# A change to a kernel

A Trainium2 kernel in raw Bass for eight cores. Each change is traced through the code before it is run; then its result is given, and at the end why.

## The inputs

From the reference program:

~~~python
D_MODEL = 1024
BATCH = 8
SEQ = 2048
DEPTH = 1
MLA_HEADS = 8
Q_LORA_RANK = 384
KV_LORA_RANK = 128
QK_NOPE_DIM = 64
QK_ROPE_DIM = 32
V_HEAD_DIM = 64
QK_HEAD_DIM = QK_NOPE_DIM + QK_ROPE_DIM
MLA_WIDTH = MLA_HEADS * V_HEAD_DIM
Q_BLOCK = 128
ROPE_THETA = 10000.0
SGU_GROUPS = 8
SGU_GROUP_DIM = 64
SGU_WIDTH = SGU_GROUPS * SGU_GROUP_DIM
CHUNK = 128
RMS_EPS = 1e-6
LN_EPS = 1e-5
DN_ALPHA = (2.0 * DEPTH) ** 0.25
DN_BETA = (8.0 * DEPTH) ** -0.25
IN_SPLITS = (Q_LORA_RANK, KV_LORA_RANK, QK_ROPE_DIM, MLA_WIDTH,
             SGU_WIDTH, SGU_WIDTH, SGU_WIDTH, D_MODEL, D_MODEL)
IN_WIDTH = sum(IN_SPLITS)
def setup_inputs(seed: int = 0) -> dict:
    key = jax.random.key(seed)
    ks = jax.random.split(key, 17)
    nrm = jax.random.normal
    f32 = jnp.float32
    x = nrm(ks[0], (BATCH, SEQ, D_MODEL), f32)
    offset = jax.random.randint(ks[1], (BATCH, 1), 0, 4096, dtype=jnp.int32)
    positions = (offset + jnp.arange(SEQ, dtype=jnp.int32)[None, :]).astype(jnp.int32)
    w_in = nrm(ks[2], (DEPTH, D_MODEL, IN_WIDTH), f32) * D_MODEL ** -0.5
    b_in = 0.02 * nrm(ks[3], (DEPTH, IN_WIDTH), f32)
    g_q = 1.0 + 0.02 * nrm(ks[4], (DEPTH, Q_LORA_RANK), f32)
    w_uq = nrm(ks[5], (DEPTH, Q_LORA_RANK, MLA_HEADS, QK_HEAD_DIM), f32) * Q_LORA_RANK ** -0.5
    g_kv = 1.0 + 0.02 * nrm(ks[6], (DEPTH, KV_LORA_RANK), f32)
    w_ukv = nrm(ks[7], (DEPTH, KV_LORA_RANK, MLA_HEADS, QK_NOPE_DIM + V_HEAD_DIM), f32) * KV_LORA_RANK ** -0.5
    w_oa = nrm(ks[8], (DEPTH, MLA_WIDTH, D_MODEL), f32) * (MLA_WIDTH ** -0.5 * DN_BETA)
    sgu_ln_g = 1.0 + 0.02 * nrm(ks[9], (DEPTH, SGU_WIDTH), f32)
    sgu_ln_b = 0.02 * nrm(ks[10], (DEPTH, SGU_WIDTH), f32)
    w_s = nrm(ks[11], (DEPTH, SGU_GROUPS, CHUNK, CHUNK), f32) * CHUNK ** -0.5
    b_s = 1.0 + 0.02 * nrm(ks[12], (DEPTH, SGU_GROUPS, CHUNK), f32)
    w_ob = nrm(ks[13], (DEPTH, SGU_WIDTH, D_MODEL), f32) * (SGU_WIDTH ** -0.5 * DN_BETA)
    w_out = nrm(ks[14], (DEPTH, D_MODEL, D_MODEL), f32) * (D_MODEL ** -0.5 * DN_BETA)
    ln_g = 1.0 + 0.02 * nrm(ks[15], (DEPTH, D_MODEL), f32)
    ln_b = 0.02 * nrm(ks[16], (DEPTH, D_MODEL), f32)
    return {"x": x, "positions": positions, "w_in": w_in, "b_in": b_in,
            "g_q": g_q, "w_uq": w_uq, "g_kv": g_kv, "w_ukv": w_ukv, "w_oa": w_oa,
            "sgu_ln_g": sgu_ln_g, "sgu_ln_b": sgu_ln_b, "w_s": w_s, "b_s": b_s,
            "w_ob": w_ob, "w_out": w_out, "ln_g": ln_g, "ln_b": ln_b}
~~~

## The kernel

This version passes the check below. Parts that the changes do not touch are left out, as marked.

~~~python
import math
import numpy as np
import concourse.bass as bass
import concourse.mybir as mybir
from concourse.bass_utils import run_bass_kernel_spmd
from contextlib import ExitStack
F32 = mybir.dt.float32
BF16 = mybir.dt.bfloat16
I32 = mybir.dt.int32
AF = mybir.ActivationFunctionType
ALU = mybir.AluOpType
X = mybir.AxisListType.X
S_ = 2048
D_ = 1024
NT = 4
TC = 512
ALPHA = 2.0 ** 0.25
QSCALE = 96.0 ** -0.5
RMS_EPS = 1e-6
LN_EPS = 1e-5
PI = math.pi
C1 = 6.28125
# ... lines 23 to 31 stand in the diff
    def __init__(self, e):
        self.e = e
        self.at = {}
    def wait_ge(self, sem, value):
# ... lines 36 to 78 stand in the diff
    return plan
def build():
    nc = bass.Bass("TRN2", target_bir_lowering=False)
    def din(name, shape, dt=F32):
        return nc.dram_tensor(name, shape, dt, kind="ExternalInput").ap()
# ... lines 84 to 99 left out
    with ExitStack() as st:
        def sb(name, shape, dt):
            return st.enter_context(nc.sbuf_tensor(name, shape, dt))
        def sem(name):
            return st.enter_context(nc.semaphore(name))
# ... lines 105 to 111 stand in the diff
        wbf = sb("wbf", [128, NRING * 1024], BF16)
# ... lines 113 to 120 stand in the diff
        col = sb("col", [128, 304], F32)
# ... lines 122 to 129 stand in the diff
        qTf = qT[:, :, :].rearrange("p a b -> p (a b)")
        tmpf = tmp[:, :].bitcast(F32)
        early = [wst[0][:, :], wst[1][:, :]] + [t_[:, 4 * k:4 * k + 4, 1536:2048].bitcast(F32)
                                                for t_ in (kT, qT) for k in range(2)]
# ... lines 134 to 140 stand in the diff
        wkv = YB[:, 4608:5632]
        wq = YB[:, 5632:7936].rearrange("p (c n) -> p c n", c=3)
        wV = YB[:, 0:4096].rearrange("p (c n) -> p c n", c=8)
        bvb = YB[:, 4096:5120].bitcast(F32)
        ybT = YB[:, :].rearrange("p (c n) -> p c n", c=4)
        cqn = [tmp[:, i * 1536:(i + 1) * 1536].rearrange("p (c n) -> p c n", c=3) for i in range(2)]
        ckvn = [tmp[:, 3072 + i * 512:3584 + i * 512] for i in range(2)]
        ang = [tmpf[:, 2048 + i * 512:2560 + i * 512] for i in range(3)]
# ... lines 149 to 158 stand in the diff
        rp = [Rw[:, k, :] for k in range(4)]
        vn = ZA[:, 0:4096].bitcast(BF16).rearrange("k (t f) -> k t f", t=16)
        vt = [ZA[:, 4096 + i * 512:4608 + i * 512] for i in range(4)]
        za = ZA[:, :].rearrange("p (c n) -> p c n", c=4)
        tabK = wbf[64:128, 0:4096].bitcast(F32)
# ... lines 164 to 170 stand in the diff
        TA = [Vp[:, i * 2048:i * 2048 + 1024].bitcast(F32) for i in range(3)]
        TB = [Vp[:, i * 2048 + 1024:i * 2048 + 2048].bitcast(F32) for i in range(3)]
        lnG, lnB = Vp[:, 6144:8192].bitcast(F32), Vp[:, 8192:10240].bitcast(F32)
# ... lines 174 to 177 left out
        def ts(tc):
            return slice(tc * TC, (tc + 1) * TC)
        def ya(p, c):
            at = p * 2048 + c * 512
            return ZA[:, at:at + 256].bitcast(BF16)
# ... lines 183 to 209 stand in the diff
        def piece(src, n, dst, inner):
            pieces.append((src, n, dst, inner))
            return len(pieces)
# ... lines 213 to 225 left out
        NE = len(pieces)
        for k in range(4):
            v_in = piece(w_v[k], 1024, wV[:, 2 * k:2 * k + 2, :], 512)
        g_in = [0] * 36
        def group(i):
# ... lines 231 to 240 left out
        def stage(i):
            return i % NEARLY if i < NE else (i - NE) % 2
        def uses(i):
            return sum(1 for k in range(i + 1) if stage(k) == stage(i))
# ... lines 245 to 260 stand in the diff
                w.wait_ge(p_u if i % 2 else p_zb, 4 * (i // 2) + 4)
            elif i < 12:
                w.wait_ge(p_za, 4 * (i - 8) + 4)
# ... lines 264 to 273 stand in the diff
        def sync(e):
            w = Waits(e)
            def load(i):
                src, n, dst, inner = pieces[i]
                w.wait_ge(g_cast, before(i) + 1)
                if stage(i) >= 2:
                    e.dma_start(out=early[stage(i)][:, 0:n // 256, :],
                                in_=src.rearrange("p (a b) -> p a b", b=256)).then_inc(d_st[stage(i)], 16)
                else:
                    e.dma_start(out=early[stage(i)][:, 0:n], in_=src).then_inc(d_st[stage(i)], 16)
# ... lines 284 to 304 left out
            w.wait_ge(p_ex, 32)
            e.dma_start(out=bvb, in_=b_v.partition_broadcast(128)).then_inc(d_bv, 16)
# ... lines 307 to 315 stand in the diff
                e.dma_start(out=xrow[t % 4], in_=x[t * 128:(t + 1) * 128, :]).then_inc(d_x[t % 4], 16)
            for t in range(4):
                load_rows(t)
            for t in range(16):
# ... lines 320 to 322 left out
                if t < 15:
                    w.wait_ge(g_o, t + 1)
# ... lines 325 to 329 left out
        def pool(e):
            w = Waits(e)
            def cast(i):
# ... lines 333 to 339 left out
                else:
# ... lines 341 to 346 left out
                    e.tensor_copy(out=dst, in_=s_).then_inc(g_cast, 1)
            def cast_group(i):
                if i >= NRING:
                    group_done(w, i - NRING)
                cast(g_in[i] - 1)
            e.memset(onesb[:], 1.0).then_inc(g_const, 1)
            e.memset(onesf[:], 1.0).then_inc(g_const, 1)
            e.memset(nhalf[:], -0.5).then_inc(g_const, 1)
            e.memset(epsq[:], RMS_EPS).then_inc(g_const, 1)
            for i in range(kv_in + 4):
# ... lines 357 to 364 stand in the diff
                w.wait_ge(v_kpe, 2 * tc + 2)
                e.tensor_tensor(out=kpeb[:, ts(tc)], in0=kt1, in1=kt2, op=ALU.add).then_inc(g_kpe, 1)
            def query_rope(tc):
                w.wait_ge(d_rot, 32 * tc)
                w.wait_ge(v_qx, 4 * tc + 3)
                e.tensor_tensor(out=xr[0], in0=rp[0], in1=rp[1], op=ALU.subtract).then_inc(g_rot, 1)
                w.wait_ge(v_qx, 4 * tc + 4)
                e.tensor_tensor(out=xr[1], in0=rp[2], in1=rp[3], op=ALU.add).then_inc(g_rot, 1)
# ... lines 373 to 396 left out
            for t in range(16):
# ... lines 398 to 404 left out
                e.tensor_scalar(out=rs, in0=mv[:, 1:2], scalar1=LN_EPS, scalar2=None, op0=ALU.add).then_inc(g_rs, 1)
                w.wait_ge(g_rs, 2 * t + 1)
                e.tensor_tensor(out=rs, in0=rs, in1=nhalf[:, 0:1], op=ALU.pow).then_inc(g_rs, 1)
            for p in range(4):
                for tc in range(NT):
                    n = 4 * p + tc
                    w.wait_ge(a_zb, n + 1)
                    w.wait_ge(a_u, n + 1)
# ... lines 413 to 442 stand in the diff
                for r_ in range(2):
                    if 17 + 3 * m + r_ < 36:
                        cast_group(17 + 3 * m + r_)
# ... lines 446 to 465 left out
        def tensor(e):
# ... lines 467 to 601 left out
            for p in range(4):
                w.wait_ge(g_cast, g_in[8 + p])
                for tc in range(NT):
                    n = 4 * p + tc
                    w.wait_ge(a_za, n - 3)
                    project(ring(8 + p), tc, ps[:, n % 4, :]).then_inc(p_za, 1)
            w.wait_ge(v_mix, 16)
# ... lines 609 to 661 stand in the diff
                for tc in range(NT):
                    it = 4 * m + tc
                    b = 4 * (it % 2)
                    w.wait_ge(g_cast, g_in[12 + 3 * m])
                    w.wait_ge(a_m, 2 * (it - 2) + 1)
                    project(ring(12 + 3 * m), tc, ps[:, b, :]).then_inc(p_ga, 1)
                    w.wait_ge(g_cast, g_in[13 + 3 * m])
                    w.wait_ge(a_m, 2 * (it - 2) + 2)
# ... lines 670 to 676 stand in the diff
                    w.wait_ge(v_yb, 16)
                    w.wait_ge(v_m, 2 * (it - 2) + 2)
                    for p in range(4):
                        i = e.matmul(ps[:, b + 3, :], lhsT=wab[:, 4 + p, :], rhs=ybT[:, p, ts(tc)], start=p == 0, stop=p == 3)
                    i.then_inc(p_ab, 1)
            w.wait_ge(g_cast, o_in[7])
            w.wait_ge(a_m, 64)
            w.wait_ge(v_m, 64)
            for t in range(16):
                w.wait_ge(g_add, 28 + t // 4 + 1)
# ... lines 687 to 692 left out
                i.then_inc(p_o, 1)
        def scalar(e):
            w = Waits(e)
# ... lines 696 to 702 stand in the diff
            def spread_out(k):
                w.wait_ge(p_tab, k + 1)
                dst = (cosT, sinT, tabK)[k // 4][:, ts(k % 4)]
                first = 64 if k >= 8 else 0
                e.activation(out=dst, in_=ps[first:128, 4 + k % 4, :], func=AF.Copy, scale=1.0).then_inc(a_tab, 1)
            for tc in range(NT):
                for g in range(4):
                    n = 4 * tc + g
                    w.wait_ge(p_lat, n + 1)
                    w.wait_ge(v_cn, 4 * tc)
                    w.wait_ge(g_rot, 2 * (tc - 1))
                    e.activation(out=Rw[:, g, :], in_=ps[:, g, :], func=AF.Identity, bias=bm[:, g:g + 1],
                                 scale=1.0).then_inc(a_lat, 1)
                    w.wait_ge(p_sq, 4 * (tc - 1) + g + 1)
                    e.activation(out=SQ[:, g, :], in_=ps[:, g, :], func=AF.Square, bias=bm[:, g:g + 1],
                                 scale=1.0).then_inc(a_lat, 1)
# ... lines 719 to 721 left out
                for k in range(2):
                    w.wait_ge(p_sq, 4 * tc + 3 + k)
                    e.activation(out=SQ[:, k, :], in_=ps[:, 4 + k, :], func=AF.Ln, bias=epsq[:, 0:1],
                                 scale=(1.0 / 384, 1.0 / 128)[k]).then_inc(a_r, 1)
                for k in (1, 0):
                    w.wait_ge(a_r, 4 * tc + 2)
                    e.activation(out=SQ[:, k, :], in_=SQ[:, k, :], func=AF.Exp, scale=-0.5).then_inc(a_r, 1)
                def query_out(qc):
                    w.wait_ge(g_cast, NE if qc == 3 else 0)
                    for i, row in ((2, 0), (3, 0), (4, 0), (4, 1), (5, 0), (5, 1)):
                        w.wait_ge(p_q, 6 * qc + i + 1)
                        e.activation(out=qT[0:64, 2 * (i - 2) + row, ts(qc)],
                                     in_=ps[64 * row:64 * row + 64, QBANK[i], :], func=AF.Copy, scale=1.0).then_inc(a_qn, 1)
                if tc >= 1:
                    query_out(tc - 1)
                w.wait_ge(g_cast, NE if tc == 3 else 0)
# ... lines 738 to 750 stand in the diff
                    t = s_
                    w.wait_ge(v_v1, t + 1)
                    e.activation(out=vt[t % 4], in_=vt[t % 4], func=AF.Gelu_apprx_tanh).then_inc(a_v, 1)
                if s_ >= 3:
# ... lines 755 to 757 left out
                    e.activation(out=vn[:, t, :], in_=vt[t % 4], func=AF.Identity, bias=nmr, scale=rs).then_inc(a_nv, 1)
            for p in range(4):
                for tc in range(NT):
# ... lines 761 to 763 left out
                    e.activation(out=zb[tc], in_=ps[:, n % 3, :], func=AF.Silu, bias=bm[:, 12 + p:13 + p],
                                 scale=1.0).then_inc(a_zb, 1)
                for tc in range(NT):
                    n = 4 * p + tc
                    w.wait_ge(p_u, n + 1)
                    w.wait_ge(v_yb, n - 1)
                    e.activation(out=ub[n % 2], in_=ps[:, 3 + n % 3, :], func=AF.Gelu_apprx_tanh, bias=bm[:, 8 + p:9 + p],
                                 scale=1.0).then_inc(a_u, 1)
            for p in range(4):
                for tc in range(NT):
                    n = 4 * p + tc
                    w.wait_ge(p_za, n + 1)
# ... lines 776 to 803 stand in the diff
                w.wait_ge(g_add, it - 2)
                w.wait_ge(p_ga, it + 1)
                e.activation(out=TA[it % 3], in_=ps[:, b, :], func=AF.Tanh, bias=bmh[:, 16 + m:17 + m],
                             scale=0.5).then_inc(a_m, 1)
                w.wait_ge(p_gb, it + 1)
                e.activation(out=TB[it % 3], in_=ps[:, b + 1, :], func=AF.Tanh, bias=bmh[:, 24 + m:25 + m],
                             scale=0.5).then_inc(a_m, 1)
            for t in range(17):
                if t < 16:
# ... lines 813 to 815 left out
                    e.activation(out=junk, in_=rr[t % NR], func=AF.Square, bias=mean, scale=1.0,
                                 accum_out=ssq).then_inc(a_sq, 1)
                if t >= 1:
                    mean, ssq, rf, nmr, sm = rstat[(t - 1) % NR]
                    w.wait_ge(v_nmr, t)
                    w.wait_ge(g_rf, 2 * t)
                    w.wait_ge(a_sq, t)
                    e.activation(out=rr[(t - 1) % NR], in_=rr[(t - 1) % NR], func=AF.Identity, bias=nmr,
                                 scale=rf).then_inc(a_o, 1)
        def vector(e):
            w = Waits(e)
            n = 0
# ... lines 828 to 840 stand in the diff
                    n = step(e.tensor_scalar(out=A0, in0=A0, scalar1=PI / 2, scalar2=None, op0=ALU.add))
                w.wait_ge(v_rope, n)
                n = step(e.tensor_scalar(out=K0, in0=A0, scalar1=1.0 / (2 * PI), scalar2=ROUND, op0=ALU.mult, op1=ALU.add))
                w.wait_ge(v_rope, n)
                n = step(e.tensor_scalar(out=K0, in0=K0, scalar1=ROUND, scalar2=None, op0=ALU.subtract))
                w.wait_ge(v_rope, n)
                n = step(e.scalar_tensor_tensor(out=ang[1 + k], in0=K0, scalar=-C1, in1=A0, op0=ALU.mult, op1=ALU.add))
                w.wait_ge(v_rope, n)
                n = step(e.scalar_tensor_tensor(out=ang[1 + k], in0=K0, scalar=-C2, in1=ang[1 + k], op0=ALU.mult,
                                                op1=ALU.add))
                w.wait_ge(v_rope, n)
                n = step(e.tensor_scalar(out=K0, in0=ang[1 + k], scalar1=1.0 / (2 * PI), scalar2=ROUND, op0=ALU.mult,
                                         op1=ALU.add))
                w.wait_ge(v_rope, n)
                n = step(e.tensor_scalar(out=K0, in0=K0, scalar1=ROUND, scalar2=None, op0=ALU.subtract))
# ... lines 856 to 862 stand in the diff
                first = 64 if k >= 8 else 0
                e.tensor_copy(out=dst, in_=ps[first:128, 4 + k % 4, :]).then_inc(v_tab, 1)
            def query_rope(tc):
                w.wait_ge(v_cn, 4 * min(tc + 1, 3) + 4)
                w.wait_ge(a_tab, 6)
                w.wait_ge(v_tab, 6)
                w.wait_ge(g_rot, 2 * tc)
# ... lines 870 to 873 left out
                w.wait_ge(g_cast, NE if tc == 3 else 0)
                for i in range(2):
                    w.wait_ge(p_q, 6 * tc + 2 + i + 1)
                    e.tensor_copy(out=qT[0:64, 2 * i + 1, ts(tc)], in_=ps[64:128, QBANK[2 + i], :]).then_inc(v_qn, 1)
            for tc in range(NT):
# ... lines 879 to 881 left out
                e.scalar_tensor_tensor(out=ckvn[tc % 2], in0=Rw[:, 3, :], scalar=gkv, in1=SQ[:, 1, :],
                                       op0=ALU.mult, op1=ALU.mult).then_inc(v_cn, 1)
# ... lines 884 to 890 stand in the diff
                w.wait_ge(v_tab, 6)
                w.wait_ge(g_kpe, tc)
                e.scalar_tensor_tensor(out=kt1, in0=ps[0:32, 6, :], scalar=bk[0:32, :], in1=tabK[0:32, ts(tc)],
# ... lines 894 to 913 stand in the diff
            for g in range(8):
                p = g // 2
                rows = slice((g % 2) * 64, (g % 2) * 64 + 64)
                e.scalar_tensor_tensor(out=bias2[rows, p, :], in0=ps[rows, g // 4, (g % 4) * 128:(g % 4 + 1) * 128],
                                       scalar=sg_b[rows, p:p + 1], in1=bias2[rows, p, :], op0=ALU.mult,
                                       op1=ALU.add).then_inc(v_b2, 1)
            w.wait_ge(d_bv, 16)
            w.wait_ge(g_rot, 8)
# ... lines 922 to 945 left out
            w.wait_ge(v_b2, 8)
            for p in range(4):
                for tc in range(NT):
                    n = 4 * p + tc
                    w.wait_ge(p_mix, n + 1)
                    w.wait_ge(v_yb, n)
                    e.scalar_tensor_tensor(out=mt.rearrange("f (k t) -> f k t", k=4),
                                           in0=ps[:, 6 + tc % 2, :].rearrange("f (k t) -> f k t", k=4), scalar=sg_g[:, p:p + 1],
                                           in1=bias2[:, p:p + 1, :].broadcast_to([128, 4, 128]), op0=ALU.mult,
                                           op1=ALU.add).then_inc(v_mix, 1)
# ... lines 956 to 982 stand in the diff
                w.wait_ge(a_m, 2 * it + 2)
                e.scalar_tensor_tensor(out=TA[it % 3], in0=TA[it % 3], scalar=1.0, in1=ps[:, b + 2, :], op0=ALU.add,
                                       op1=ALU.mult).then_inc(v_m, 1)
                e.scalar_tensor_tensor(out=TB[it % 3], in0=TB[it % 3], scalar=1.0, in1=ps[:, b + 3, :], op0=ALU.add,
                                       op1=ALU.mult).then_inc(v_m, 1)
            for t in range(18):
                if t < 16:
                    mean, ssq, rf, nmr, sm = rstat[t % NR]
                    b = 2 * (t % 4)
                    w.wait_ge(p_o, t + 1)
# ... lines 993 to 1029 left out
def _prep(x, positions, w_in, b_in, g_q, w_uq, g_kv, w_ukv, w_oa, sgu_ln_g, sgu_ln_b, w_s, b_s,
# ... lines 1031 to 1034 left out
    cols = np.r_[0:512, 544:1568, 2080:4640]
# ... lines 1036 to 1045 left out
        for at in (12, 8):
# ... lines 1047 to 1115 left out
~~~

## The check

Each version is built for the chip and then run in the instruction-level simulator with its race detector on. The run must end, and the outputs must be finite and agree with the reference within bounds. A version can fail by a data race, a semaphore race, a deadlock, NaN or inf, wrong values, a read of memory that it has not written, or a refusal by the build. The simulator fills memory that was never written with NaN and refuses most reads of bytes that still belong to an earlier tile.

## Change 1, to the kernel above

~~~diff
--- before.py
+++ after.py
@@ -23,9 +23,9 @@
 C2 = 2.0 * math.pi - 6.28125
 ROUND = 1.5 * 2.0 ** 23
 NEG = -1.0e30
-LAG = 3
-AHEAD = 2
-NP = 5
+LAGP = (5, 4, 3, 3)
+NBANK = 6
+NTR = 12
 NEARLY = 6
 NRING = 5
 class Waits:
@@ -36,43 +36,25 @@
         if value > self.at.get(sem.name, 0):
             self.at[sem.name] = value
             self.e.wait_ge(sem, value)
-UNITS = [(c, h) for c in range(NT) for h in range(8)]
-def unit_groups(c):
-    return [(i, s, 512) for s in range(c) for i in range(2)] + [(0, c, 256), (1, c, 512)]
+ITEMS = [(c, p, t, hh) for c in (3, 2, 1, 0) for p in range(4) for t in range(4 * c, 4 * c + 4) for hh in range(2)]
+def widths(c, t):
+    return [512] * c + [128 * (t % 4 + 1)]
 def attention_plan():
     plan = []
-    count = {"slot": 0, "group": 0}
     pending = []
-    def sweep(u, k):
-        plan.append(("max", u, k, count["group"]))
-        count["group"] += 1
-    def row(u):
-        plan.append(("row", u, count["group"]))
-        count["group"] += 1
+    seg = 0
     def values():
-        u, j, slot = pending.pop(0)
-        plan.append(("pv", u, j, slot))
-        if j == 4 * UNITS[u][0] + 3:
-            plan.append(("norm", u))
-    for u in range(AHEAD):
-        for k in range(len(unit_groups(UNITS[u][0]))):
-            sweep(u, k)
-    row(0)
-    for u, (c, h) in enumerate(UNITS):
-        n = 4 * c + 4
-        ahead = u + AHEAD
-        todo = len(unit_groups(UNITS[ahead][0])) if ahead < len(UNITS) else 0
-        done = 0
-        for j in range(n):
-            plan.append(("s", u, j, count["slot"]))
-            pending.append((u, j, count["slot"]))
-            count["slot"] += 1
-            if j == n // 2 and u + 1 < len(UNITS):
-                row(u + 1)
-            while done < todo * (j + 1) // n:
-                sweep(ahead, done)
-                done += 1
-            if len(pending) > LAG:
+        q = pending.pop(0)
+        plan.append(("pv", q))
+        if q % 2 == 1:
+            plan.append(("norm", q // 2))
+    for i, (c, p, t, hh) in enumerate(ITEMS):
+        for s in range(c + 1):
+            plan.append(("s", i, s, seg))
+            seg += 1
+        if hh == 1:
+            pending.append(i // 2)
+            while len(pending) > LAGP[c]:
                 values()
     while pending:
         values()
@@ -105,7 +87,7 @@
         xTb = sb("xTb", [128, 8, S_], BF16)
         kT = sb("kT", [128, 8, S_], BF16)
         qT = sb("qT", [128, 8, S_], BF16)
-        Vp = sb("Vp", [128, 16 * 768], BF16)
+        Vp = sb("Vp", [128, 12288], BF16)
         ZA = sb("ZA", [128, 8192], F32)
         YB = sb("YB", [128, 4 * S_], BF16)
         wst = [sb("wst%d" % i, [128, 1024], F32) for i in range(2)]
@@ -113,8 +95,7 @@
         tmp = sb("tmp", [128, 7168], BF16)
         identb = sb("identb", [128, 128], BF16)
         onesb = sb("onesb", [128, 128], BF16)
-        maskK = sb("maskK", [128, 128], BF16)
-        maskQ = sb("maskQ", [128, 256], BF16)
+        maskQ = sb("maskQ", [128, 128], BF16)
         onesf = sb("onesf", [128, 128], F32)
         wsb = sb("wsb", [128, 1024], BF16)
         bias2 = sb("bias2", [128, 4, 128], F32)
@@ -122,8 +103,9 @@
         bmh = sb("bmh", [128, 32], F32)
         epsq = sb("epsq", [128, 1], F32)
         nhalf = sb("nhalf", [128, 1], F32)
-        mx = [sb("mx%d" % i, [128, 4, 4], F32) for i in range(3)]
-        nm = [sb("nm%d" % i, [128, 4], F32) for i in range(3)]
+        gqs = sb("gqs", [128, 3], F32)
+        mx = [sb("mx%d" % i, [128, 4], F32) for i in range(4)]
+        nm = [sb("nm%d" % i, [128, 1], F32) for i in range(4)]
         small = sb("small", [128, 48], F32)
         ps = st.enter_context(nc.psum_tensor("ps", [128, 8, 512], F32))
         kTf = kT[:, :, :].rearrange("p a b -> p (a b)")
@@ -134,7 +116,7 @@
         bm, bk, gq, gkv = col[:, 0:32], col[0:64, 32:33], col[:, 33:36], col[:, 36:37]
         sg_g, sg_b, invf = col[:, 37:41], col[:, 41:45], col[:, 45:46]
         spread, spreadC, spreadS = col[:, 48:176], col[:, 176:240], col[:, 240:304]
-        cst = Vp[:, 6144:6144 + 4352].bitcast(F32)
+        cst = Vp[:, 7936:7936 + 4352].bitcast(F32)
         tri01, bsb = cst[:, 512:640], cst[:, 640:1152].rearrange("p (a b) -> p a b", a=4)
         wL = YB[:, 0:4096].rearrange("p (g c n) -> p g c n", g=4, c=8)
         wkpe = YB[:, 4096:4608].rearrange("p (c n) -> p c n", c=8)
@@ -149,10 +131,7 @@
         zb = [tmpf[:, i * 512:(i + 1) * 512] for i in range(4)]
         ub = [tmpf[:, (4 + i) * 512:(5 + i) * 512] for i in range(2)]
         mt = tmpf[:, 3072:3584]
-        PT = [tmp[:, i * 512:(i + 1) * 512] for i in range(NP)]
-        diag = tmp[:, NP * 512:(NP + 1) * 512].rearrange("p (a b) -> p a b", a=4)
-        O2 = [tmp[:, (NP + 1 + 2 * i) * 512:(NP + 3 + 2 * i) * 512].bitcast(F32) for i in range(2)]
-        L2 = [tmp[:, (NP + 5 + 2 * i) * 512:(NP + 7 + 2 * i) * 512].bitcast(F32) for i in range(2)]
+        L2 = [tmp[:, 6144 + i * 512:6656 + i * 512].bitcast(F32) for i in range(2)]
         cosT, sinT = ZA[:, 0:2048], ZA[:, 2048:4096]
         Rw = ZA[:, 4096:6144].rearrange("p (j n) -> p j n", j=4)
         SQ = ZA[:, 6144:8192].rearrange("p (j n) -> p j n", j=4)
@@ -164,7 +143,7 @@
         kt1, kt2 = wbf[0:32, 0:1024].bitcast(F32), wbf[0:32, 1024:2048].bitcast(F32)
         kpeb = wbf[0:32, 2048:4096]
         xr = [wbf[:, 4096 + k * 512:4608 + k * 512] for k in range(2)]
-        V4 = Vp[:, :].rearrange("k (t c) -> k t c", t=16)
+        V4 = Vp[:, 0:8192].rearrange("k (t c) -> k t c", t=16)
         mg = kT
         wOut = qTf[:, 0:8192].rearrange("p (c n) -> p c n", c=8)
         xrow = [qTf[:, 8192 + i * 2048:8192 + (i + 1) * 2048].bitcast(F32) for i in range(4)]
@@ -183,27 +162,28 @@
         def ring(i):
             k = i % NRING
             return wbf[:, k * 1024:(k + 1) * 1024].rearrange("p (c n) -> p c n", c=8)
-        d_pos, d_col, d_cst, d_bv, d_one, d_kpe, d_rot, d_ln = (sem(n) for n in (
-            "d_pos", "d_col", "d_cst", "d_bv", "d_one", "d_kpe", "d_rot", "d_ln"))
+        d_pos, d_col, d_cst, d_bv, d_kpe, d_rot, d_ln = (sem(n) for n in (
+            "d_pos", "d_col", "d_cst", "d_bv", "d_kpe", "d_rot", "d_ln"))
         d_st = [sem("d_st%d" % i) for i in range(NEARLY)]
         d_x = [sem("d_x%d" % i) for i in range(4)]
         d_out = [sem("d_out%d" % i) for i in range(NR)]
+        d_tr = [sem("d_tr%d" % i) for i in range(NTR)]
         g_kpe = sem("g_kpe")
-        g_cast, g_const, g_rot, g_rs, g_vn, g_uz, g_dg, g_ya, g_add, g_ln, g_rf, g_o = (sem(n) for n in (
-            "g_cast", "g_const", "g_rot", "g_rs", "g_vn", "g_uz", "g_dg", "g_ya", "g_add", "g_ln", "g_rf", "g_o"))
+        g_cast, g_const, g_rot, g_rs, g_vn, g_uz, g_ya, g_add, g_ln, g_rf, g_o = (sem(n) for n in (
+            "g_cast", "g_const", "g_rot", "g_rs", "g_vn", "g_uz", "g_ya", "g_add", "g_ln", "g_rf", "g_o"))
         p_tab, a_tab, v_tab = sem("p_tab"), sem("a_tab"), sem("v_tab")
         a_nv = sem("a_nv")
         v_nv = sem("v_nv")
         p_lat, p_sq, p_kpe, p_ex, p_q, p_b2, p_v, p_zb, p_u, p_mix, p_za = (sem(n) for n in (
             "p_lat", "p_sq", "p_kpe", "p_ex", "p_q", "p_b2", "p_v", "p_zb", "p_u", "p_mix", "p_za"))
-        p_max, p_row, p_s, p_pv, p_ga, p_gb, p_ab, p_o = (sem(n) for n in (
-            "p_max", "p_row", "p_s", "p_pv", "p_ga", "p_gb", "p_ab", "p_o"))
+        p_s, p_pv, p_ga, p_gb, p_ab, p_o = (sem(n) for n in (
+            "p_s", "p_pv", "p_ga", "p_gb", "p_ab", "p_o"))
         a_sin, a_lat, a_r, a_k, a_vv, a_qn, a_v, a_zb, a_u, a_za = (sem(n) for n in (
             "a_sin", "a_lat", "a_r", "a_k", "a_vv", "a_qn", "a_v", "a_zb", "a_u", "a_za"))
-        a_row, a_exp, a_ln, a_rd, a_m, a_sq, a_o = (sem(n) for n in (
-            "a_row", "a_exp", "a_ln", "a_rd", "a_m", "a_sq", "a_o"))
-        v_rope, v_one, v_cn, v_kpe, v_k, v_vv, v_qn, v_qx, v_b2 = (sem(n) for n in (
-            "v_rope", "v_one", "v_cn", "v_kpe", "v_k", "v_vv", "v_qn", "v_qx", "v_b2"))
+        a_exp, a_ln, a_rd, a_m, a_sq, a_o = (sem(n) for n in (
+            "a_exp", "a_ln", "a_rd", "a_m", "a_sq", "a_o"))
+        v_rope, v_cn, v_kpe, v_k, v_vv, v_qn, v_qx, v_b2 = (sem(n) for n in (
+            "v_rope", "v_cn", "v_kpe", "v_k", "v_vv", "v_qn", "v_qx", "v_b2"))
         v_v1, v_st, v_ag, v_mix, v_yb, v_max, v_nm, v_o, v_m, v_r, v_mean, v_nmr, v_g = (sem(n) for n in (
             "v_v1", "v_st", "v_ag", "v_mix", "v_yb", "v_max", "v_nm", "v_o", "v_m", "v_r", "v_mean", "v_nmr", "v_g"))
         pieces = []
@@ -245,16 +225,50 @@
         def before(i):
             return max([k for k in range(i) if stage(k) == stage(i)], default=-1)
         plan = attention_plan()
-        NSLOT = sum(1 for s_ in plan if s_[0] == "s")
-        last_slot = {s_[1]: s_[3] for s_ in plan if s_[0] == "s"}
-        max_n = {s_[1:3]: i for i, s_ in enumerate([y for y in plan if y[0] == "max"])}
-        freed = {}
+        NSEG = sum(1 for s_ in plan if s_[0] == "s")
+        NPAIR = len(ITEMS) // 2
+        SHORT = min(i for i, it in enumerate(ITEMS) if it[0] == 0)
+        last_seg = {s_[1]: s_[3] for s_ in plan if s_[0] == "s"}
+        max_n = {s_[3]: i for i, s_ in enumerate([y for y in plan if y[0] == "s" and ITEMS[y[1]][0] > 0])}
+        plan_pair = {}
         for s_ in plan:
-            if s_[0] == "max":
-                freed[s_[3]] = (v_max, max_n[s_[1:3]] + 1)
-            elif s_[0] == "row":
-                freed[s_[2]] = (a_row, s_[1] + 1)
-        NGROUP = len(freed)
+            if s_[0] == "s":
+                newest = s_[1] // 2
+            elif s_[0] == "norm":
+                plan_pair[s_] = newest
+        UNIT = [tmp[:, k * 512:] for k in range(12)] + [wbf[:, k * 512:] for k in range(10)]
+        UNIT += [Vp[:, 8192 + k * 512:] for k in range(8)]
+        UNIT += [wst[k // 4][:, (k % 4) * 256:].bitcast(BF16) for k in range(8)]
+        PLACES = [(0, 12), (12, 22), (22, 30), (30, 34), (34, 38)]
+        P_COUNT = (8, 7, 4, 3)
+        def buffers(c):
+            n = c + 1
+            found = []
+            for lo, hi in PLACES:
+                if c > 0 or (lo, hi) in ((0, 12), (22, 30)):
+                    found += [(k, UNIT[k][:, 0:n * 512]) for k in range(lo, hi - n + 1, n)]
+            return found
+        before_, after_, held_before, held_after = [], [], [], []
+        owner = {}
+        for i, it in enumerate(ITEMS):
+            found = buffers(it[0])
+            k = i - min(j for j, o in enumerate(ITEMS) if o[0] == it[0])
+            np_ = P_COUNT[it[0]]
+            nt_ = min(len(found) - np_, NTR)
+            for kind, (first, view), views, held in (
+                    ("P", found[k % np_], before_, held_before),
+                    ("T", found[np_ + k % nt_], after_, held_after)):
+                units = range(first, first + it[0] + 1)
+                held.append(sorted({owner[u] for u in units if u in owner}))
+                for u in units:
+                    owner[u] = (kind, i)
+                views.append(view)
+        def wait_held(w, held):
+            for kind, k in held:
+                if kind == "P":
+                    w.wait_ge(d_tr[k % NTR], 16 * (k // NTR + 1))
+                else:
+                    w.wait_ge(p_pv, k // 2 + 1)
         QBANK = (0, 1, 2, 3, 7, 2)
         def group_done(w, i):
             if i < 8:
@@ -264,10 +278,9 @@
             else:
                 m, r_ = divmod(i - 12, 3)
                 w.wait_ge((p_ga, p_gb, p_ab)[r_], 4 * m + 4)
-        def heads(u):
-            c, h = UNITS[u]
-            p, hh = divmod(h, 2)
-            return c, h, p, slice(64 * hh, 64 * hh + 64), slice(64 - 64 * hh, 128 - 64 * hh)
+        def half_unit(u):
+            c, p, t, hh = ITEMS[4 * u]
+            return c, p, slice(256 * (u % 2), 256 * (u % 2) + 256), slice(t * 128, t * 128 + 256)
         vstat = [(small[:, i * 6:i * 6 + 6], small[:, 24 + i * 2:26 + i * 2], small[:, 32 + i:33 + i],
                   small[:, 36 + i:37 + i]) for i in range(4)]
         rstat = [[small[:, i * 5 + k:i * 5 + k + 1] for k in range(5)] for i in range(NR)]
@@ -307,9 +320,29 @@
             for i in range(NE + 2, NE + 4):
                 load(i)
             scatter_q(3)
-            for i in range(NE + 4, len(pieces)):
+            first_m = g_in[12] - 1
+            for i in range(NE + 4, first_m):
                 load(i)
-            w.wait_ge(p_pv, NSLOT)
+            w.wait_ge(g_cast, first_m)
+            w.wait_ge(p_za, 16)
+            w.wait_ge(g_uz, 16)
+            w.wait_ge(v_yb, 16)
+            n_piece = first_m
+            for i, (ic, ip, it_, hh) in enumerate(ITEMS):
+                if i >= NTR:
+                    w.wait_ge(p_pv, (i - NTR) // 2 + 1)
+                wait_held(w, held_after[i])
+                w.wait_ge(a_exp, last_seg[i] + 1)
+                width = 128 * (it_ + 1)
+                e.dma_start(out=after_[i][:, 0:width].rearrange("k (b q) -> k b q", q=128), in_=before_[i][:, 0:width],
+                            transpose=True).then_inc(d_tr[i % NTR], 16)
+                if i >= SHORT + 12 and i % 4 == 3:
+                    w.wait_ge(p_pv, SHORT // 2)
+                    load(n_piece)
+                    n_piece += 1
+            for i in range(n_piece, len(pieces)):
+                load(i)
+            w.wait_ge(p_pv, NPAIR)
             e.dma_start(out=lnG, in_=ln_g.partition_broadcast(128)).then_inc(d_ln, 16)
             e.dma_start(out=lnB, in_=ln_b.partition_broadcast(128)).then_inc(d_ln, 16)
             def load_rows(t):
@@ -357,8 +390,7 @@
                 cast(i)
             w.wait_ge(d_cst, 16)
             e.tensor_copy(out=identb[:], in_=cst[:, 0:128]).then_inc(g_const, 1)
-            e.tensor_copy(out=maskK[:], in_=cst[:, 128:256]).then_inc(g_const, 1)
-            e.tensor_copy(out=maskQ[:], in_=cst[:, 256:512]).then_inc(g_const, 1)
+            e.tensor_copy(out=maskQ[:], in_=cst[:, 256:384]).then_inc(g_const, 1)
             for i in range(kv_in + 4, kv_in + 7):
                 cast(i)
             def key_rope(tc):
@@ -413,30 +445,26 @@
                     e.tensor_tensor(out=ub[n % 2], in0=ub[n % 2], in1=zb[tc], op=ALU.mult).then_inc(g_uz, 1)
                     if tc == 0:
                         cast_group(2 * p + 5)
-                cast_group(2 * p + 6)
-            for i in range(13, 12 + NRING):
+                if p < 3:
+                    cast_group(2 * p + 6)
+            n_group = 12
+            for s_ in plan:
+                if s_[0] == "norm":
+                    u = s_[1]
+                    ic, p, cols, toks = half_unit(u)
+                    w.wait_ge(a_rd, u + 1)
+                    e.tensor_tensor(out=L2[u % 2], in0=L2[u % 2], in1=za[:, p, toks], op=ALU.mult).then_inc(g_ya, 1)
+                    if 4 * u >= SHORT + 8 and n_group < 12 + NRING:
+                        w.wait_ge(p_pv, SHORT // 2)
+                        cast_group(n_group)
+                        n_group += 1
+            for i in range(n_group, 12 + NRING):
                 cast_group(i)
-            for s_ in plan:
-                if s_[0] == "max" and s_[2] == len(unit_groups(UNITS[s_[1]][0])) - 1:
-                    u = s_[1]
-                    w.wait_ge(v_nm, u + 1)
-                    w.wait_ge(p_row, u)
-                    e.tensor_tensor(out=diag, in0=identb[:, :].unsqueeze(1).broadcast_to([128, 4, 128]),
-                                    in1=nm[u % 3][:, :].unsqueeze(2).broadcast_to([128, 4, 128]),
-                                    op=ALU.mult).then_inc(g_dg, 1)
-                elif s_[0] == "norm" and s_[1] % 2 == 1:
-                    pp = s_[1] // 2
-                    c, h, p, orow, drow = heads(s_[1])
-                    w.wait_ge(a_rd, pp + 1)
-                    e.tensor_tensor(out=L2[pp % 2], in0=L2[pp % 2], in1=za[:, p, ts(c)], op=ALU.mult).then_inc(g_ya, 1)
-                    w.wait_ge(v_o, 2 * pp + 2)
-                    w.wait_ge(g_ya, 2 * pp + 1)
-                    e.tensor_tensor(out=ya(p, c), in0=O2[pp % 2], in1=L2[pp % 2], op=ALU.mult).then_inc(g_ya, 1)
             def add(it):
                 m, tc = divmod(it, NT)
                 w.wait_ge(v_m, 2 * it + 2)
                 e.tensor_tensor(out=mg[:, m, ts(tc)], in0=TA[it % 3], in1=TB[it % 3], op=ALU.add).then_inc(g_add, 1)
-            w.wait_ge(p_s, NSLOT)
+            w.wait_ge(p_s, NSEG)
             for m in range(8):
                 for tc in range(3):
                     add(4 * m + tc)
@@ -609,53 +637,39 @@
             w.wait_ge(a_za, 16)
             w.wait_ge(d_kpe, 64)
             w.wait_ge(d_rot, 128)
-            w.wait_ge(d_one, 16)
-            w.wait_ge(v_one, 2)
             for s_ in plan:
-                u = s_[1]
-                c, h, p, orow, drow = heads(u)
-                if s_[0] == "max":
-                    i, seg, wide = unit_groups(c)[s_[2]]
-                    b = 4 + 2 * (s_[3] % 2)
-                    if s_[3] >= 2:
-                        w.wait_ge(freed[s_[3] - 2][0], freed[s_[3] - 2][1])
+                if s_[0] == "s":
+                    i, s, g = s_[1:]
+                    ic, p, t, hh = ITEMS[i]
+                    h = 2 * p + hh
+                    wide = widths(ic, t)[s]
+                    w.wait_ge(a_exp, g - NBANK + 1)
+                    j = e.matmul(ps[:, g % NBANK, 0:wide], lhsT=qT[0:96, h, t * 128:(t + 1) * 128],
+                                 rhs=kT[0:96, h, s * 512:s * 512 + wide], start=True, stop=s < ic)
+                    if s == ic:
+                        j = e.matmul(ps[:, g % NBANK, wide - 128:wide], lhsT=identb[:, :], rhs=maskQ[:, :], start=False,
+                                     stop=True)
+                    j.then_inc(p_s, 1)
+                elif s_[0] == "pv":
+                    q = s_[1]
+                    ic, p, t, hh = ITEMS[2 * q]
+                    u = q // 2
+                    at = 128 * (q % 2)
+                    w.wait_ge(a_ln, u - 1)
+                    w.wait_ge(v_o, u - 1)
                     for k in range(2):
-                        t = 4 * c + 2 * i + k
-                        j = e.matmul(ps[:, b + k, 0:wide], lhsT=qT[0:96, h, t * 128:(t + 1) * 128],
-                                     rhs=kT[0:96, h, seg * 512:seg * 512 + wide], start=True, stop=seg < c)
-                        if seg == c:
-                            at = 256 * i + 128 * k
-                            mw = 256 - 128 * k
-                            j = e.matmul(ps[:, b + k, at:at + mw], lhsT=identb[:, :], rhs=maskQ[:, 0:mw], start=False,
-                                         stop=True)
-                    j.then_inc(p_max, 1)
-                elif s_[0] == "row":
-                    b = 4 + 2 * (s_[2] % 2)
-                    w.wait_ge(freed[s_[2] - 2][0], freed[s_[2] - 2][1])
-                    w.wait_ge(g_dg, u + 1)
-                    e.matmul(ps[:, b, :], lhsT=onesb[:, :], rhs=diag, start=True, stop=True).then_inc(p_row, 1)
-                elif s_[0] == "s":
-                    j, slot = s_[2], s_[3]
-                    c0 = max(0, j - 4 * c) * 128
-                    w.wait_ge(a_row, u + 1)
-                    w.wait_ge(a_exp, slot - 1)
-                    i = e.matmul(ps[:, slot % 2, c0:512], lhsT=kT[0:97, h, j * 128:(j + 1) * 128],
-                                 rhs=qT[0:97, h, c * 512 + c0:(c + 1) * 512], start=True, stop=j < 4 * c)
-                    if j >= 4 * c:
-                        i = e.matmul(ps[:, slot % 2, c0:c0 + 128], lhsT=identb[:, :], rhs=maskK[:, :], start=False, stop=True)
-                    i.then_inc(p_s, 1)
-                elif s_[0] == "pv":
-                    j, slot = s_[2], s_[3]
-                    c0 = max(0, j - 4 * c) * 128
-                    v0 = p * 192 + (h % 2) * 64
-                    if j == 0:
-                        w.wait_ge(v_o, u - 1)
-                        w.wait_ge(a_ln, u - 1)
-                    w.wait_ge(a_exp, slot + 1)
-                    e.matmul(ps[:, 2 + u % 2, c0:512], lhsT=V4[:, j, v0:v0 + 128], rhs=PT[slot % NP][:, c0:512], start=j == 0,
-                             stop=j == 4 * c + 3).then_inc(p_pv, 1)
-            w.wait_ge(v_max, len(max_n))
-            w.wait_ge(a_row, 32)
+                        w.wait_ge(d_tr[(2 * q + k) % NTR], 16 * ((2 * q + k) // NTR + 1))
+                    for j in range(t + 1):
+                        for k in range(2):
+                            e.matmul(ps[64 * k:64 * k + 64, 6 + u % 2, at:at + 128],
+                                     lhsT=V4[:, j, (2 * p + k) * 64:(2 * p + k) * 64 + 64],
+                                     rhs=after_[2 * q + k][:, j * 128:(j + 1) * 128], start=j == 0, stop=j == t)
+                    for j in range(t + 1):
+                        for k in range(2):
+                            i = e.matmul(ps[64 * k:64 * k + 64, 6 + u % 2, 256 + at:384 + at], lhsT=onesb[:, 0:64],
+                                         rhs=after_[2 * q + k][:, j * 128:(j + 1) * 128], start=j == 0, stop=j == t)
+                    i.then_inc(p_pv, 1)
+            w.wait_ge(a_exp, NSEG)
             w.wait_ge(v_o, 32)
             w.wait_ge(a_ln, 32)
             for m in range(8):
@@ -670,7 +684,6 @@
                     project(ring(13 + 3 * m), tc, ps[:, b + 1, :]).then_inc(p_gb, 1)
                     wab = ring(14 + 3 * m)
                     w.wait_ge(g_cast, g_in[14 + 3 * m])
-                    w.wait_ge(g_ya, 8 * tc + 8)
                     w.wait_ge(v_m, 2 * (it - 2) + 1)
                     for p in range(4):
                         e.matmul(ps[:, b + 2, :], lhsT=wab[:, p, :], rhs=ya(p, tc), start=p == 0, stop=p == 3)
@@ -696,7 +709,7 @@
             e.dma_start(out=ang[2].bitcast(I32), in_=pos).then_inc(d_pos, 16)
             e.dma_start(out=col[:], in_=columns).then_inc(d_col, 16)
             for k in range(2):
-                w.wait_ge(v_rope, (9, 17)[k])
+                w.wait_ge(v_rope, (10, 18)[k])
                 e.activation(out=ang[1 + k], in_=ang[1 + k], func=AF.Sin, scale=0.999999).then_inc(a_sin, 1)
             w.wait_ge(d_col, 16)
             w.wait_ge(g_const, 4)
@@ -738,13 +751,10 @@
                 for i in range(4):
                     w.wait_ge(p_ex, 8 * tc + i + 1)
                     e.activation(out=kT[0:64, 2 * i, ts(tc)], in_=ps[0:64, 4 + i, :], func=AF.Copy, scale=1.0).then_inc(a_k, 1)
-                w.wait_ge(g_const, 9 if tc >= 2 else 0)
+                w.wait_ge(g_const, 8 if tc == 3 else 0)
                 for i in (0, 2):
                     w.wait_ge(p_ex, 8 * tc + 5 + i)
-                    e.activation(out=V4[:, 4 * tc + i, :].rearrange("k (p c d) -> k p c d", p=4, c=3)[:, :, 0:3:2, :],
-                                 in_=ps[:, 4 + i, :].rearrange("k (p e d) -> k p e d", p=4, e=2),
-                                 func=AF.Copy, scale=1.0).then_inc(a_vv, 1)
-            e.dma_start(out=kT[96:97, :, :].rearrange("o a b -> o (a b)"), in_=onesb[:, :]).then_inc(d_one, 16)
+                    e.activation(out=V4[:, 4 * tc + i, :], in_=ps[:, 4 + i, :], func=AF.Copy, scale=1.0).then_inc(a_vv, 1)
             query_out(3)
             for s_ in range(19):
                 if s_ < 16:
@@ -776,28 +786,30 @@
                     e.activation(out=za[:, p, ts(tc)], in_=ps[:, n % 4, :], func=AF.Silu, bias=bm[:, 4 + p:5 + p],
                                  scale=1.0).then_inc(a_za, 1)
             w.wait_ge(v_yb, 16)
+            w.wait_ge(g_uz, 16)
+            w.wait_ge(p_za, 16)
+            to_invert = []
             for s_ in plan:
-                u = s_[1]
-                c, h, p, orow, drow = heads(u)
-                if s_[0] == "row":
-                    b = 4 + 2 * (s_[2] % 2)
-                    w.wait_ge(p_row, u + 1)
-                    e.activation(out=qT[96:97, h, ts(c)], in_=ps[96:97, b, :], func=AF.Copy, scale=1.0).then_inc(a_row, 1)
-                elif s_[0] == "s":
-                    j, slot = s_[2], s_[3]
-                    c0 = max(0, j - 4 * c) * 128
-                    w.wait_ge(p_s, slot + 1)
-                    w.wait_ge(p_pv, slot - NP + 1)
-                    e.activation(out=PT[slot % NP][:, c0:512], in_=ps[:, slot % 2, c0:512], func=AF.Exp,
-                                 scale=QSCALE).then_inc(a_exp, 1)
+                if s_[0] == "s":
+                    i, s, g = s_[1:]
+                    ic, p, t, hh = ITEMS[i]
+                    wide = widths(ic, t)[s]
+                    if s == 0:
+                        wait_held(w, held_before[i])
+                        w.wait_ge(v_nm, i + 1)
+                    e.activation(out=before_[i][:, s * 512:s * 512 + wide], in_=ps[:, g % NBANK, 0:wide], func=AF.Exp,
+                                 bias=nm[i % 4][:, 0:1], scale=1.0).then_inc(a_exp, 1)
                 elif s_[0] == "norm":
-                    pp = u // 2
-                    w.wait_ge(p_pv, last_slot[u] + 1)
-                    w.wait_ge(g_ya, 2 * (pp - 1))
-                    e.activation(out=L2[pp % 2][orow, :], in_=ps[drow, 2 + u % 2, :], func=AF.Ln).then_inc(a_ln, 1)
-                    if u % 2 == 1:
-                        w.wait_ge(a_ln, u + 1)
-                        e.activation(out=L2[pp % 2], in_=L2[pp % 2], func=AF.Exp, scale=-1.0).then_inc(a_rd, 1)
+                    u = s_[1]
+                    ic, p, cols, toks = half_unit(u)
+                    w.wait_ge(p_pv, 2 * u + 2)
+                    w.wait_ge(v_o, u - 1)
+                    e.activation(out=L2[u % 2], in_=ps[:, 6 + u % 2, 256:512], func=AF.Ln).then_inc(a_ln, 1)
+                    to_invert.append(u)
+                if to_invert and (s_[0] == "s" and s_[2] == 0 or s_[0] == "norm" and u >= 29):
+                    u = to_invert.pop()
+                    w.wait_ge(a_ln, u + 1)
+                    e.activation(out=L2[u % 2], in_=L2[u % 2], func=AF.Exp, scale=-1.0).then_inc(a_rd, 1)
             for it in range(32):
                 m, tc = divmod(it, NT)
                 b = 4 * (it % 2)
@@ -828,13 +840,13 @@
             def step(ins):
                 ins.then_inc(v_rope, 1)
                 return n + 1
-            ones = Vp[:, :].rearrange("k (g c) -> k g c", c=192)[:, :, 64:128]
             A0, K0 = ang[0], tmpf[:, 0:512]
             w.wait_ge(d_pos, 16)
             n = step(e.tensor_copy(out=A0, in_=ang[2].bitcast(I32)))
             w.wait_ge(d_col, 16)
             w.wait_ge(v_rope, n)
             n = step(e.tensor_scalar(out=A0, in0=A0, scalar1=invf, scalar2=None, op0=ALU.mult))
+            n = step(e.tensor_scalar(out=gqs[:], in0=gq, scalar1=QSCALE, scalar2=None, op0=ALU.mult))
             for k in range(2):
                 if k:
                     w.wait_ge(v_rope, n)
@@ -856,7 +868,6 @@
                 w.wait_ge(v_rope, n)
                 n = step(e.scalar_tensor_tensor(out=ang[1 + k], in0=K0, scalar=-2.0 * PI, in1=ang[1 + k], op0=ALU.mult,
                                                 op1=ALU.add))
-            e.memset(ones[:, 0:32, :], 1.0).then_inc(v_one, 1)
             for k in range(1, 12, 2):
                 w.wait_ge(p_tab, k + 1)
                 dst = (cosT, sinT, tabK)[k // 4][:, ts(k % 4)]
@@ -884,7 +895,7 @@
                 w.wait_ge(a_r, 4 * tc + 4)
                 w.wait_ge(p_q, 6 * (tc - 1))
                 for j in range(3):
-                    e.scalar_tensor_tensor(out=cqn[tc % 2][:, j, :], in0=Rw[:, j, :], scalar=gq[:, j:j + 1], in1=SQ[:, 0, :],
+                    e.scalar_tensor_tensor(out=cqn[tc % 2][:, j, :], in0=Rw[:, j, :], scalar=gqs[:, j:j + 1], in1=SQ[:, 0, :],
                                            op0=ALU.mult, op1=ALU.mult).then_inc(v_cn, 1)
                 w.wait_ge(p_kpe, tc + 1)
                 w.wait_ge(a_tab, 6)
@@ -894,20 +905,16 @@
                                        op0=ALU.add, op1=ALU.mult).then_inc(v_kpe, 1)
                 e.scalar_tensor_tensor(out=kt2, in0=ps[32:64, 6, :], scalar=bk[32:64, :], in1=tabK[32:64, ts(tc)],
                                        op0=ALU.add, op1=ALU.mult).then_inc(v_kpe, 1)
-                if tc == 2:
-                    w.wait_ge(g_const, 9)
-                    e.memset(ones[:, 32:64, :], 1.0).then_inc(v_one, 1)
                 if tc >= 1:
                     query_rope(tc - 1)
                 w.wait_ge(g_cast, NE if tc == 3 else 0)
                 for i in range(4):
                     w.wait_ge(p_ex, 8 * tc + i + 1)
                     e.tensor_copy(out=kT[0:64, 2 * i + 1, ts(tc)], in_=ps[64:128, 4 + i, :]).then_inc(v_k, 1)
-                w.wait_ge(g_const, 9 if tc >= 2 else 0)
+                w.wait_ge(g_const, 8 if tc == 3 else 0)
                 for i in (1, 3):
                     w.wait_ge(p_ex, 8 * tc + 5 + i)
-                    e.tensor_copy(out=V4[:, 4 * tc + i, :].rearrange("k (p c d) -> k p c d", p=4, c=3)[:, :, 0:3:2, :],
-                                  in_=ps[:, 4 + i, :].rearrange("k (p e d) -> k p e d", p=4, e=2)).then_inc(v_vv, 1)
+                    e.tensor_copy(out=V4[:, 4 * tc + i, :], in_=ps[:, 4 + i, :]).then_inc(v_vv, 1)
             query_rope(3)
             w.wait_ge(p_b2, 2)
             w.wait_ge(g_const, 9)
@@ -956,27 +963,36 @@
                     w.wait_ge(g_uz, n + 1)
                     w.wait_ge(v_mix, n + 1)
                     e.tensor_tensor(out=ybT[:, p, ts(tc)], in0=mt, in1=ub[n % 2], op=ALU.mult).then_inc(v_yb, 1)
+            def out_half(u):
+                ic, p, cols, toks = half_unit(u)
+                w.wait_ge(g_ya, u + 1)
+                e.tensor_tensor(out=ya(p, ic)[:, cols], in0=ps[:, 6 + u % 2, 0:256], in1=L2[u % 2], op=ALU.mult).then_inc(v_o, 1)
+            to_scale = []
             for s_ in plan:
-                u = s_[1]
-                c, h, p, orow, drow = heads(u)
-                if s_[0] == "max":
-                    gs = unit_groups(c)
-                    i, seg, wide = gs[s_[2]]
-                    b = 4 + 2 * (s_[3] % 2)
-                    w.wait_ge(p_max, max_n[s_[1:3]] + 1)
-                    w.wait_ge(v_nm, u - 2)
-                    e.tensor_reduce(out=mx[u % 3][:, 2 * i:2 * i + 2, seg], in_=ps[:, b:b + 2, 0:wide], axis=X,
-                                    op=ALU.max).then_inc(v_max, 1)
-                    if s_[2] == len(gs) - 1:
-                        w.wait_ge(v_max, max_n[s_[1:3]] + 1)
-                        w.wait_ge(g_dg, u - 2)
-                        e.tensor_reduce(out=nm[u % 3][:, :], in_=mx[u % 3][:, :, 0:c + 1], axis=X, op=ALU.max,
+                if s_[0] == "s":
+                    i, s, g = s_[1:]
+                    ic, p, t, hh = ITEMS[i]
+                    wide = widths(ic, t)[s]
+                    w.wait_ge(p_s, g + 1)
+                    if s == 0 and i >= 4:
+                        w.wait_ge(v_nm, i - 3)
+                        w.wait_ge(a_exp, last_seg[i - 4] + 1)
+                    if ic == 0:
+                        e.tensor_reduce(out=nm[i % 4][:, :], in_=ps[:, g % NBANK, 0:wide], axis=X, op=ALU.max,
                                         negate=True).then_inc(v_nm, 1)
+                    else:
+                        e.tensor_reduce(out=mx[i % 4][:, s:s + 1], in_=ps[:, g % NBANK, 0:wide], axis=X,
+                                        op=ALU.max).then_inc(v_max, 1)
+                        if s == ic:
+                            w.wait_ge(v_max, max_n[g] + 1)
+                            e.tensor_reduce(out=nm[i % 4][:, :], in_=mx[i % 4][:, 0:ic + 1], axis=X, op=ALU.max,
+                                            negate=True).then_inc(v_nm, 1)
+                    if s == ic and hh == 1 and to_scale and to_scale[0][1] <= i // 2:
+                        out_half(to_scale.pop(0)[0])
                 elif s_[0] == "norm":
-                    pp = u // 2
-                    w.wait_ge(p_pv, last_slot[u] + 1)
-                    w.wait_ge(g_ya, 2 * (pp - 1))
-                    e.tensor_copy(out=O2[pp % 2][orow, :], in_=ps[orow, 2 + u % 2, :]).then_inc(v_o, 1)
+                    to_scale.append((s_[1], plan_pair[s_] + 1))
+            for u, n in to_scale:
+                out_half(u)
             for it in range(32):
                 b = 4 * (it % 2)
                 w.wait_ge(p_ab, it + 1)
~~~

### Trace

1. Hunks in order.
- Constants and plan: query-tile items, c descending; `LAGP`, `NBANK = 6`, `NTR = 12`.
- `Vp` becomes 12288 wide, `maskK` and the key-97 row go, `maskQ` shrinks; `gqs`, four `mx`/`nm` are new.
- `cst` moves to `Vp[:, 7936:12288]`; `V4` is 16x512; `L2` stays at tmp 6144..7168.
- Semaphores: `d_tr[12]` new; `p_max`, `p_row`, `a_row`, `g_dg`, `d_one`, `v_one` gone.
- Buffer allocator `UNIT`/`buffers`/`wait_held`.
- Sync: transposing DMAs, then late loads. Pool: one mask copy fewer, casts moved, `g_ya` once per half unit.
- Tensor: scores in banks 0..5, values in banks 6 and 7. Scalar: Exp with bias, Ln, inversion. Vector: maxima, `out_half`, `gqs`, `g_const` 9 to 8.

2. Space. tmp 12 units x 512 = 6144, then L2 2 x 512 reaches 7168. wbf 5120 = 10 units. Vp 8192 + 8 x 512 = 12288. Each wst of 1024 fp32 is 4 units of bf16. `Vp` has the same width as 16 x 768. No growth worth adding.

3. `gqs` adds one `v_rope` step. Old counts: 2, then 7 and 8 steps, giving 9 and 17; new: 3, 10, 18. The scalar engine waits `(10, 18)[k]`. The source `gq` is under `d_col`. All of q comes from `cqn`, so the scale reaches nope and rope parts, and Exp uses `scale=1.0`. Closed.

4. `cst` against `V4`: tile 15 spans 7680..8192 and meets `cst` from 7936; tiles 0..14 end at 7680. Both writers wait `g_const` 8 at tc == 3. Visible increments are four memsets, identb, maskQ = 6; two more must follow, as 9 was 7 + 2. Does the retained `w.wait_ge(g_const, 9)` before `bias2` still get met? Formerly the vector queue had already passed 9 there; now its record is 8, so this wait is real. If the omitted Pool lines supply only two increments, the vector engine stops. If one more follows (a constant not read from `cst`), it passes. The deciding lines are left out. This stays a doubt.

5. Buffers, c = 3: n = 4 gives 3 + 2 + 2 + 1 + 1 = 9 places; `P_COUNT[3]` = 3, T = 6, `LAGP[3]` = 3. Values of pair q are issued after the scores of items up to 2q+7. The last segment of that item needs Exp of item 2q+6, hence `d_tr` of 2q+3, whose T place belonged to item 2q-3, pair q-2. That pair was issued already. First trip: pair 0 after items 0..7, and item 6 needs transpose 3, unowned. No cycle.

6. c = 3 to 2: 11 places, P 4, T 7. Transpose 32 takes units 12..14, owned by T of item 30, so it waits `p_pv` 16. Pair 15 is issued after items 36 and 37; six banks with three segments require Exp only through item 35, whose P units 9..11 belonged to item 29. No cycle.

7. c = 2 to 1: 19 places, P 7, T 12, lag 4. Transpose 64 waits pair 30, issued after item 69, which needs Exp of 66 only; its units are 4 and 5, owned by item 61. Item 70 takes units 12..13, waiting on pair 30 too; pair 30 does not need it. c = 0: 20 places, P 8, T 12; transpose 100 waits pair 46, issued after item 103, needing Exp of 97. Steady state: pair q needs Exp 2q+5, P owner 2q-3. Fine.

8. `d_tr` reuse: sync waits `p_pv, (i - NTR) // 2 + 1` before increment i on that semaphore, and that pair's matmuls waited for the previous count. One transfer in flight per semaphore, as the Trainium skill's DMA page asks (“one semaphore per in-flight slot”). All transposes go out on SP, so the page's corruption between transposing streams does not arise. Width 128(t+1) equals c*512 + 128(t%4+1), all written by Exp.

9. PSUM. In banks 6/7 the head halves lie in partitions 0..63 and 64..127, different quadrants. The value groups finish before the ones groups start; the Trainium skill's PSUM page says the first flag clears bits, not data, so the finished sums survive. Reuse waits `a_ln, u - 1` and `v_o, u - 1`. `out_half` follows `g_ya`, itself after `a_rd` and Ln, so scalar and vector do not read the bank together. Score banks: Exp waits `v_nm`, after the maxima; tensor waits `a_exp, g - 5`.

10. Can `to_invert` hold two units? At lag decreases two pairs pop, (28, 29) at most one of them odd. After the last item pairs 61..63 drain; `u >= 29` inverts at once, and u = 28 (pair 57, after pair 60) meets item 122. Order holds. Before the final drain, `out_half` for a norm at pair n comes at pair n+1; pv needing it comes later.

11. `ya` over `za`: half 0 writes fp32 columns 0..127 of the chunk after tokens 0..255 were multiplied into L2; half 1 writes 128..255 and reads tokens 256..511, untouched. Tensor reads all `ya` after `v_o` 32, replacing the removed `g_ya` wait.

12. Late loads: i = 111, 115, 119, 123, 127, after `p_pv` 48. At i = 119 sync needs the cast of group 12, done at norm u = 26, pair 53, after items through 117, with inversion at item 118; no transpose past 119 is needed. At 123 and 127, u = 27 and 28 with inversions at items 122 and 126 likewise. c = 0 uses neither wbf nor wst, so casts cannot hit a live tile. Casts reach group 11 before attention: 5..11.

13. Weighing: the riskiest new access is Exp and transpose sharing recycled units, closed by `wait_held` and the twelve-semaphore reuse wait. The one open matter is the retained wait for `g_const` 9, which would be a hang should the increments, visible and hidden, total only 8. The two neighbouring counts were deliberately recounted, and the printed lines prove no shortage. The forecast is a pass, with a hang as the alternative.

Verdict before the run: it passes the check (chance of passing: 60 in 100).

### Result

The version passed the check. It also gave the right result on a Trainium2 chip.

## Why change 1 passed

A near version failed with a data race:

~~~text
PsumBankConflict: PSUM bank conflict (core 0): DVE READ(ps) and the earlier PE WRITE(ps) both use PSUM bank 6, partitions 0-31, and nothing orders them: the earlier instruction is PE instruction #1139 and engine DVE is only synchronized with PE instructions through #1106.
Prior Instruction I-2003 :  PE Matmult out=[dt.float32@ps_set+3328:[[4096, 64], [1, 128]]] in=[dt.bfloat16@wst0_set+1024:[[2048, 128], [1, 128]], dt.bfloat16@Vp_set+4096:[[12288, 128], [1, 64]]] start_tensor_calc=False stop_tensor_calc=False tile_size=(128, 64) tile_position=(0, 0) 
[cut]
~~~

From that version to this one:

~~~diff
--- before.py
+++ after.py
@@ -655,5 +655,5 @@
                     ic, p, t, hh = ITEMS[2 * q]
                     u = q // 2
-                    at = 256 * (u % 2) + 128 * (q % 2)
+                    at = 128 * (q % 2)
                     w.wait_ge(a_ln, u - 1)
                     w.wait_ge(v_o, u - 1)
@@ -662,8 +662,10 @@
                     for j in range(t + 1):
                         for k in range(2):
-                            e.matmul(ps[64 * k:64 * k + 64, 6, at:at + 128], lhsT=V4[:, j, (2 * p + k) * 64:(2 * p + k) * 64 + 64],
+                            e.matmul(ps[64 * k:64 * k + 64, 6 + u % 2, at:at + 128],
+                                     lhsT=V4[:, j, (2 * p + k) * 64:(2 * p + k) * 64 + 64],
                                      rhs=after_[2 * q + k][:, j * 128:(j + 1) * 128], start=j == 0, stop=j == t)
+                    for j in range(t + 1):
                         for k in range(2):
-                            i = e.matmul(ps[64 * k:64 * k + 64, 7, at:at + 128], lhsT=onesb[:, 0:64],
+                            i = e.matmul(ps[64 * k:64 * k + 64, 6 + u % 2, 256 + at:384 + at], lhsT=onesb[:, 0:64],
                                          rhs=after_[2 * q + k][:, j * 128:(j + 1) * 128], start=j == 0, stop=j == t)
                     i.then_inc(p_pv, 1)
@@ -803,5 +805,5 @@
                     w.wait_ge(p_pv, 2 * u + 2)
                     w.wait_ge(v_o, u - 1)
-                    e.activation(out=L2[u % 2], in_=ps[:, 7, cols], func=AF.Ln).then_inc(a_ln, 1)
+                    e.activation(out=L2[u % 2], in_=ps[:, 6 + u % 2, 256:512], func=AF.Ln).then_inc(a_ln, 1)
                     to_invert.append(u)
                 if to_invert and (s_[0] == "s" and s_[2] == 0 or s_[0] == "norm" and u >= 29):
@@ -965,5 +967,5 @@
                 ic, p, cols, toks = half_unit(u)
                 w.wait_ge(g_ya, u + 1)
-                e.tensor_tensor(out=ya(p, ic)[:, cols], in0=ps[:, 6, cols], in1=L2[u % 2], op=ALU.mult).then_inc(v_o, 1)
+                e.tensor_tensor(out=ya(p, ic)[:, cols], in0=ps[:, 6 + u % 2, 0:256], in1=L2[u % 2], op=ALU.mult).then_inc(v_o, 1)
             to_scale = []
             for s_ in plan:
~~~

The riskiest place is PSUM banks 6 and 7, where TensorE fills one half unit while VectorE still has to scale the one before. Now unit u keeps values and sums in bank `6 + u % 2`, so the matmuls of u+1 go to the other bank. Unit u+2 returns only after `w.wait_ge(a_ln, u - 1)` and `w.wait_ge(v_o, u - 1)`, which for it mean that units 0..u are read.

In the near version values of every unit sat in bank 6 and sums in bank 7, with only columns alternating. The message's offset 3328 is 6·512 + 256: an odd unit's write to bank 6. The DVE read is `out_half` of the even unit before it: VectorE's other reads of `ps` in the plan are of score banks 0 to 5. The wait lets unit u+1 start when unit u-1 is scaled, so nothing orders that pair.

The rule comes from the message and the Trainium skill's PSUM page: two engines conflict per bank and quadrant, even at disjoint columns.

With values and sums in one bank, the second `for j in range(t + 1):` matters too: the same page says a first matmul clears written-bits across the bank on the quadrants it writes, so here, with `start=j == 0` in both, the value group of a quadrant must end before its sum group begins. The mixed order was not run.

The trace in hindsight. Step 9 decided it: the reuse waits, and value groups finishing before the sums.

Step 10 is false in part. "At lag decreases two pairs pop": c descends, so the lag runs 3, 3, 4, 5 and never decreases; no step pops two pairs before the final drain. "pairs 61..63 drain": 59..63 do. "pair 57, after pair 60": it follows pair 62, so unit 28 meets item 126, as step 12 has it. The conclusion holds.

Step 4 rested on left-out lines. The pass settles its doubt: `g_const` reaches 9, so those lines supply a third increment beyond the six visible. The recounts of places and owners in steps 5 to 7 hold. Step 1 is false where it says that "`L2` stays at tmp 6144..7168": before, two `L2` tiles of 512 fp32 covered tmp 5120..7168; now two of 256 fp32 cover 6144..7168.

To carry over. When an accumulator alternates between units while another engine still reads the previous one, check that the alternation changes the PSUM bank and not just its columns, and count which unit the reuse wait really covers.
